# A change to a kernel

A Trainium2 kernel in Tile for eight cores. Each change is traced through the code before it is run; then its result is given, and at the end why.

## The inputs

From the reference program:

~~~python
D_MODEL = 1024
BATCH = 1
SEQ = 512
DEPTH = 1
CTX_LEN = 256
GRID_W = 64
NORM_EPS = 1e-6
A_GROUPS = 8
A_WIDTH = 1024
A_GW = A_WIDTH // A_GROUPS
A_CHUNK = 128
B_HEADS = 8
B_HEAD_DIM = 128
B_WIDTH = B_HEADS * B_HEAD_DIM
B_CHUNK = 64
SHORT_CONV = 3
D_FF = 2816
FFN_CONV = 3
OFF_K = 0
OFF_V = OFF_K + B_WIDTH
OFF_BA = OFF_V + B_WIDTH
OFF_Q = OFF_BA + 4 * B_HEADS
OFF_Z = OFF_Q + B_WIDTH
OFF_U = OFF_Z + B_WIDTH
OFF_AV = OFF_U + A_WIDTH
OFF_GA = OFF_AV + A_WIDTH
OFF_GB = OFF_GA + D_MODEL
IN_COLS = OFF_GB + D_MODEL
STATE_COLS = OFF_Q
kernel_name = 'hybrid_gmlp_gdn_dit_block'
_first_inputs = setup_float32
_narrow_inputs = setup_float32
~~~

The reference program's inputs, by name, type and shape, before any split over the cores:

~~~text
x: bfloat16 [1, 512, 1024]
c: bfloat16 [1, 1024]
ctx: bfloat16 [1, 256, 1024]
c_ctx: bfloat16 [1024]
w_mod: bfloat16 [1, 1024, 6144]
b_mod: bfloat16 [1, 6144]
norm1_g: bfloat16 [1, 1024]
w_in: bfloat16 [1, 1024, 8224]
conv_qkv: bfloat16 [1, 3, 3072]
a_log: bfloat16 [1, 2, 8]
dt_bias: bfloat16 [1, 2, 8]
onorm_g: bfloat16 [1, 128]
w_proj_b: bfloat16 [1, 1024, 1024]
a_ln_g: bfloat16 [1, 1024]
a_ln_b: bfloat16 [1, 1024]
a_ws: bfloat16 [1, 8, 128, 128]
a_bs: bfloat16 [1, 8, 128]
w_proj_a: bfloat16 [1, 1024, 1024]
w_out: bfloat16 [1, 1024, 1024]
norm2_g: bfloat16 [1, 1024]
w_up: bfloat16 [1, 1024, 5632]
ffn_conv_w: bfloat16 [1, 3, 2816]
ffn_conv_b: bfloat16 [1, 2816]
w_down: bfloat16 [1, 2816, 1024]
final_g: bfloat16 [1024]
~~~

## The kernel

This version passes the check below. Parts that the changes do not touch are left out, as marked.

~~~python
import numpy as np
import ml_dtypes
from concourse import mybir
import concourse.bass as bass
BF = mybir.dt.bfloat16
F32 = mybir.dt.float32
I32 = mybir.dt.int32
I16 = mybir.dt.int16
ALU = mybir.AluOpType
AF = mybir.ActivationFunctionType
G8 = [list(range(8))]
EPS = 1e-6
D = 1024
NB = 1056 + 1024
OFF_K, OFF_V, OFF_BA, OFF_Q = 0, 1024, 2048, 2080
OFF_Z, OFF_U, OFF_AV, OFF_GA = 3104, 4128, 5152, 6176
A8 = ("core_a", "core_b", "hbm")
LEVELS = [1, 2, 4, 8, 16, 32, 64]
def input_shard_spec():
    return {
        "x": (None, A8, None),
        "ctx": (None, A8, None),
# ... lines 23 to 38 left out
    def add(name, m):
        nonlocal pos
        cols[name] = (pos, pos + m.shape[1])
        pos += m.shape[1]
        mats.append(m.astype(np.float32))
# ... lines 44 to 58 left out
def kernel(tc, ins, outs):
    nc = tc.nc
    V, S, T, P = nc.vector, nc.scalar, nc.tensor, nc.gpsimd
# ... lines 62 to 66 left out
    ps = es.enter_context(tc.psum_pool(name="ps", bufs=1))
    es1 = ExitStack()
    eb = es1.enter_context(tc.sbuf_pool(name="eb", bufs=1))
    def bank(name, shape, dt=F32, tag="b"):
        return ps.tile(shape, dt, name=name, tag=tag, bufs={"b": 5, "f": 2, "a": 1}[tag])
    cur = [eb]
    def tile(name, shape, dt=BF, pool=None, tag=None):
        return (pool or cur[0]).tile(shape, dt, name=name, **({"tag": tag, "bufs": 1} if tag else {}))
# ... lines 75 to 77 left out
    def C(name):
        a, b = ccol[name]
        return cst[:, a:b]
# ... lines 81 to 88 left out
    def rows(eng, t, r0, ap, n=128):
        k = ap.shape[-1] // n
        eng.dma_start(out=t[r0 : r0 + k, 0:n], in_=ap.rearrange("o (k p) -> (o k) p", p=n))
# ... lines 92 to 103 left out
    dtb = tile("dtb", [128, 2])
    P.dma_start(out=alog[:], in_=ins["a_log"].rearrange("o d h -> o (d h)").broadcast_to([128, 2]))
    P.dma_start(out=dtb[:], in_=ins["dt_bias"].rearrange("o d h -> o (d h)").broadcast_to([128, 2]))
    cvp = tile("cvp", [3, 3, 128])
    P.dma_start(out=cvp[:], in_=ins["conv_qkv"][0].rearrange("t (w c) -> t w c", w=3)[:, :, bass.ds(pid * 128, 128)])
    nc.scalar.dma_start(out=cst[:, 256:], in_=ctab[:, 256:])
    def wslice(name, off, n=128):
        t = tile(name, [128, 8, n], tag=name)
        d = nc.sync.dma_start(out=t[:], in_=w_in[:, bass.ds(pid * n + off, n)].rearrange("(k p) f -> p k f", p=128))
        return t, d
# ... lines 114 to 130 left out
    def ld(eng, out_, in_):
        later.append(eng.dma_start(out=out_, in_=in_))
# ... lines 133 to 137 left out
    lnb = tile("lnb", [128, 128])
    ld(nc.sync, lnb[:], ins["a_ln_b"].broadcast_to([128, 128]))
    ong = tile("ong", [128, 128])
    ld(nc.sync, ong[:], ins["onorm_g"].broadcast_to([128, 128]))
    wm2 = tile("wm2", [128, 8, 512])
    ld(nc.sync, wm2[:], w_mod[:, bass.ds(pid * 512 + 2048, 512)].rearrange("(k p) f -> p k f", p=128))
# ... lines 144 to 151 left out
    def big(name, src, k, n, pool=None):
        t = tile(name, [128, k, n], pool=pool)
        for h in range(0, k, 2):
            later.append(nc.sync.dma_start(out=t[:, h : h + 2, :], in_=src[h * 128 : (h + 2) * 128, :].rearrange("(k p) f -> p k f", p=128)))
        return t
    wpa = big("wpa", ins["w_proj_a"][0], 8, 1024, sb)
    wpb = big("wpb", ins["w_proj_b"][0], 8, 1024, sb)
    wo = big("wo", ins["w_out"][0], 8, 1024, sb)
    xg = tile("xg", [128, 8, 8, 64], pool=sb)
    cg = tile("cg", [128, 8, 8, 32], pool=sb)
# ... lines 162 to 169 left out
    def open_cc(stack, tiles):
        ccx[0] = stack.enter_context(tc.collective(replica_groups=G8, shared_outs=[t[:] for t in tiles], sems=len(tiles)))
        ccx[1] = iter(ccx[0].sems)
    es2 = ExitStack()
    open_cc(es2, allout)
    def gather(dst, src, pat="R p f -> S p R f", rearr=False):
        cc = ccx[0]
        sem = next(ccx[1])
        inc = cc.remote_dma_broadcast_einops(dst, src, remote_sem=sem, **{"rearrange" if rearr else "repeat": pat})
        cc.wait_inc(sem, inc, acquire=[dst])
    def order(i_, j_, cls=mybir.DependencyClass.NoSync):
        tc.add_manual_dep(i_.ins, j_.ins.name, mybir.DependencyInfo(cls, mybir.DependencyReason.DATA), reason="order")
        return i_
    def nosync(i_, j_):
        return order(i_, j_)
    def sync(i_, j_):
        return order(i_, j_, mybir.DependencyClass.Sync)
    def warm(n, after):
        p = bank("warm", [128, 512], F32, "f")
        for _ in range(n):
            after = nosync(T.matmul(p[:], C("id"), cst[:, 0:512], start=True, stop=True), after)
        return after
    def rsqrt(x, shape, name):
        y = tile(name + "_y", shape, F32)
        t = tile(name + "_t", shape, F32)
        V.tensor_scalar(t[:].bitcast(I32), x.bitcast(I32), 1, None, ALU.logical_shift_right)
        V.tensor_scalar(y[:].bitcast(I32), t[:].bitcast(I32), -1, 0x5F3759DF, ALU.mult, ALU.add)
        for _ in range(2):
            V.scalar_tensor_tensor(t[:], x, -0.5, y[:], ALU.mult, ALU.mult)
            V.tensor_tensor(t[:], t[:], y[:], ALU.mult)
            V.scalar_tensor_tensor(y[:], t[:], 1.5, y[:], ALU.add, ALU.mult)
        return y
    pws = {}
    for nm_, e_ in (("m", -0.5), ("p", 0.5)):
        t_ = tile("pw" + nm_, [128, 1], F32, pool=sb)
        V.memset(t_[:], e_)
        pws[e_] = t_
    def power(x, shape, name, e, op0=None, s0=0.0):
        y = tile(name, shape, F32)
        if op0 is not None:
            P.tensor_scalar(y[:], x, s0, None, op0)
            x = y[:]
        return y, P.tensor_tensor(y[:], x, pws[e][0 : shape[0], 0:1].broadcast_to(shape), ALU.pow)
    sqj = tile("sqj", [96, D], tag="sqj")
    ssa = tile("ssa", [96, 2], F32)
    sq_i = S.activation(sqj[:, 0:512], xin[:, 0:512], AF.Square, accum_out=ssa[:, 0:1])
    V.tensor_tensor_reduce(sqj[:, 512:1024], xin[:, 512:1024], xin[:, 512:1024], 1.0, D * EPS, ALU.mult, ALU.add, ssa[:, 1:2])
    Yt = [[tile(f"Y{d}{l}", [128, 6, 128], pool=sb, tag=f"Y{d}{l}") for l in range(6)] for d in range(2)]
# ... lines 218 to 225 left out
    th = tile("cth", [128, 16], F32)
    nosync(S.activation(th[:], pT[:, 0:16], AF.Tanh, scale=0.5), sq_i)
    V.scalar_tensor_tensor(th[:], th[:], 1.0, pT[:, 0:16], ALU.add, ALU.mult)
    cT = tile("cT", [128, 8, 2], pool=sb)
    cT_i = V.tensor_scalar(cT[:].rearrange("p k v -> p v k"), th[:].rearrange("p (v k) -> p v k", v=2), 0.5, None, ALU.mult)
    ssx = tile("ssx", [96, 1], F32)
    ssx_i = nosync(V.tensor_scalar(ssx[:], ssa[:, 0:1], ssa[:, 1:2], 1.0 / D, ALU.add, ALU.mult), cT_i)
    rsx, rsx_i = power(ssx[:], [96, 1], "rsx", -0.5)
    nosync(rsx_i, zero_i)
    xn = tile("xn", [96, D], tag="xn")
    xn_i = V.tensor_scalar(xn[:, 0:512], xin[:, 0:512], rsx[:], None, ALU.mult)
# ... lines 237 to 241 left out
    pnp = bank("pnp", [128, 10], BF)
    nosync(T.transpose(pnp[:], prn[:, :], cst[0:10, 0:10]), m1_i)
    pN = tile("pN", [128, 10], F32)
    nosync(V.tensor_copy(pN[:], pnp[:]), xn_i)
    n1T, b1T = pN[:, 0:8], pN[:, 8:10]
    m1s = tile("m1s", [128, 2, 2], F32)
    V.tensor_tensor(m1s[:], m1p[:], b1T.unsqueeze(2).broadcast_to([128, 2, 2]), ALU.add)
    fl = lambda t: t[:].rearrange("p a b -> p (a b)")
    fl3 = lambda t: t[:].rearrange("p r a b -> p r (a b)")
    gather(m1g[:], fl(m1s))
    cxp = bank("cxp", [128, 8, 32], BF)
    for k in range(8):
# ... lines 254 to 259 left out
    A1 = tile("A1", [128, 8, 2], F32)
    V.scalar_tensor_tensor(A1[:], m1v[:, 8:16, :], 1.0, n1T.unsqueeze(2).broadcast_to([128, 8, 2]), ALU.add, ALU.mult)
    xts = tile("xts", [128, 8, 64])
    cts = tile("cts", [128, 8, 32])
    ctf = tile("ctf", [128, 8, 32], F32)
    bc = lambda ap, n: ap.broadcast_to([128, 8, n])
    V.tensor_tensor(ctf[:], cxp[:], bc(A1[:, :, 1:2], 32), ALU.mult)
    V.tensor_tensor(cts[:], ctf[:], bc(m1v[:, 0:8, 1:2], 32), ALU.add)
    gather(fl3(cg), fl(cts))
    gate = None
    for k in range(8):
# ... lines 271 to 274 left out
        pgate = ins_
    gather(fl3(xg), fl(xts))
    def pg(i_):
        tc.add_manual_dep(i_.ins, pgate.ins.name, mybir.DependencyInfo(mybir.DependencyClass.Sync, mybir.DependencyReason.DATA), reason="keep the queue free")
        return i_
    def tok_mm(outf, h, nt, w, after=None):
        for t in range(nt):
            for k in range(8):
                i_ = T.matmul(outf(t), h[:, k, 128 * t : 128 * t + 128], w[:, k, :], start=k == 0, stop=k == 7)
                if after is not None:
                    order(i_, after)
        return i_
    pe = [None]
    def pe_order(i_):
        if pe[0] is not None:
            order(i_, pe[0])
        pe[0] = i_
        return i_
    def mm(o, l, r, start, stop):
        return pe_order(T.matmul(o, l, r, start=start, stop=stop))
    def tr(o, i_):
        return pe_order(T.transpose(o, i_, C("id")))
    fills = []
    def fill(n):
        for _ in range(min(n, len(fills))):
            fills.pop(0)()
    hx = tile("hx", [128, 8, 512])
    hc = tile("hc", [128, 8, 256])
# ... lines 303 to 307 left out
    for l, d in yz[4:]:
        nosync(zero(l, d), hc_i)
    for k in range(8):
        hx_i = V.tensor_copy(hx[:, k, :].rearrange("p (r f) -> p r f", r=8), xg[:, :, k, :])
    wbs = tile("wbs", [128, 8, 4])
    pg(P.tensor_copy(wbs[:].unsqueeze(3), wba[:].rearrange("p k (c h) -> p k c h", h=8)[:, :, :, bass.ds(pid, 1)]))
    cvtp = bank("cvtp", [128, 3, 4], BF, "f")
    cvT = tile("cvT", [128, 3, 3], F32)
    dg = tile("dg", [128, 9, 128])
    def proj_c(w, h, n, tag):
        st = {}
        def go(k):
            if k == 0:
                st["p"] = bank("pj", [128, n], F32, tag)
            mm(st["p"][:].rearrange("p (r f) -> p r f", r=8), w[:, k, :], h[:, :, k, :], k == 0, k == 7)
            if k == 7:
                st["r"] = eb.tile([128, n], BF, name="cvr", tag=f"cvr{n}", bufs=2)
                st["i"] = S.activation(st["r"][:], st["p"][:], AF.Copy)
        return st, [lambda k=k: go(k) for k in range(8)]
    def conv_c(st, wi, n, dst, tag, after=None):
        s2 = {}
        def go(k):
            r = st["r"]
            if k == 0:
                s2["y"] = bank("cv", [128, n], F32, tag)
            y = s2["y"]
            if k == 0:
                mm(y[:], dg[:, 3 * wi + 1, :], r[:], True, False)
            elif k == 1:
                mm(y[:, 1:n], dg[:, 3 * wi, :], r[:, 0 : n - 1], False, False)
            else:
                mm(y[:, 0 : n - 1], dg[:, 3 * wi + 2, :], r[:, 1:n], False, True)
                u = eb.tile([128, n], BF, name="cvu", tag=f"cvu{n}", bufs=2)
                t_ = s2["t"] = S.activation(u[:], y[:], AF.Tanh, scale=0.5)
                if after is not None:
                    nosync(t_, after[0])
                s2["v"] = V.scalar_tensor_tensor(dst, u[:], 1.0, y[:], ALU.add, ALU.mult)
        return s2, [lambda k=k: go(k) for k in range(3)]
    def run(ts):
        for t_ in ts:
            t_()
    def toks(src, n, nm, tag, evac):
        st = {}
        def go(t):
            if t == 0:
                st["tp"] = bank("tp" + nm, [128, n, 128], BF, tag)
            tr(st["tp"][:, t, :], src[:, t * 128 : (t + 1) * 128])
            if t == n - 1:
                evac(st["tp"])
        return [lambda t=t: go(t) for t in range(n)]
    def proj_tm(w, tag, st):
        def go(t, k):
            if t == 0 and k == 0:
                st["p"] = bank("pt", [128, 4, 128], F32, tag)
            st["i"] = mm(st["p"][:, t, :], hx[:, k, 128 * t : 128 * t + 128], w[:, k, :], k == 0, k == 7)
        return [lambda t=t, k=k: go(t, k) for t in range(4) for k in range(8)]
    def proj_cm(w, j0, tag, done):
        st = {}
        def go(b, k):
            if b == 0 and k == 0:
                st["p"] = bank("pu", [128, 512], F32, tag)
            mm(st["p"][:, 256 * b : 256 * b + 256].rearrange("p (r f) -> p r f", r=4), w[:, k, j0 : j0 + 128], xg[:, 4 * b : 4 * b + 4, k, :], k == 0, k == 7)
            if b == 1 and k == 7:
                done(st["p"])
        return [lambda b=b, k=k: go(b, k) for b in range(2) for k in range(8)]
    kT = tile("kT", [128, 768])
    qT = tile("qT", [128, 512])
    vT = tile("vT", [128, 768])
    st_kc, t_kc = proj_c(wk, cg, 256, "b")
    st_kx, t_kx = proj_c(wk, xg, 512, "b")
    pe[0] = warm_i
    run(t_kc)
    for k in range(3):
        pe_order(T.transpose(cvtp[:, k, 0:3], cvp[:, k, :], cst[0:3, 0:3]))
    V.tensor_copy(cvT[:], cvtp[:, :, 0:3])
    for i in range(9):
        i_ = V.tensor_scalar(dg[:, i, :], C("id"), cvT[:, i // 3, i % 3 : i % 3 + 1], None, ALU.mult)
        if i > 2:
            order(i_, hx_i)
    run(conv_c(st_kc, 0, 256, kT[:, 0:256], "b")[1])
    xrp = bank("xrp", [128, 8, 64], BF, "b")
    xrp_0 = None
    for k in range(8):
        i_ = pe_order(T.transpose(xrp[:, k, :], xin[0:64, k * 128 : (k + 1) * 128], cst[0:64, 0:64]))
        xrp_0 = xrp_0 or i_
    xT = tile("xT", [128, 8, 64], pool=sb)
    xrp_c = V.tensor_copy(xT[:], xrp[:])
    run(t_kx)
    kcv, t_ = conv_c(st_kx, 0, 512, kT[:, 256:768], "b")
    run(t_)
    bap = bank("bap", [128, 6, 4])
    for t in range(6):
        for k in range(8):
            src = hc[:, k, 128 * t : 128 * t + 128] if t < 2 else hx[:, k, 128 * t - 256 : 128 * t - 128]
            mm(bap[:, t, :], src, wbs[:, k, :], k == 0, k == 7)
    za = tile("za", [128, 6, 2], F32)
    V.tensor_tensor(za[:], bap[:, :, 2:4], dtb[:].unsqueeze(1).broadcast_to([128, 6, 2]), ALU.add)
    zab = tile("zab", [128, 6, 2], F32)
    zab_i = V.scalar_tensor_tensor(zab[:], za[:], -1.0, za[:], ALU.mult, ALU.min)
    tb = tile("tb", [128, 6, 2], F32)
    tb_i = S.activation(tb[:], bap[:, :, 0:2], AF.Tanh, scale=0.5)
    S.activation(zab[:], zab[:], AF.Exp)
    eal = tile("eal", [128, 2], F32)
    nosync(S.activation(eal[:], alog[:], AF.Exp), pgate)
    zln = tile("zln", [128, 6, 2], F32)
    ln_i = nosync(S.activation(zln[:], zab[:], AF.Ln, bias=1.0), kcv["t"])
    nosync(ln_i, tb_i)
    lexp_i = nosync(S.activation(one1[:], one1[:], AF.Exp), ln_i)
    sq = tile("rksq", [128, 6, 128], tag="rksq")
    order(V.tensor_tensor(sq[:].rearrange("p t f -> p (t f)"), kT[:], kT[:], ALU.mult), zab_i)
    beta = tile("beta", [128, 2, 6], F32)
    V.tensor_scalar(beta[:].rearrange("p d t -> p t d"), tb[:], -0.5, -0.5, ALU.mult, ALU.add)
    av = {}
    t_av = proj_tm(wav, "a", av)
    run(t_av[0:16])
    ssp = bank("rkssp", [128, 6])
    for t in range(6):
        mm(ssp[:, t : t + 1], sq[:, t, :], C("ones")[:, 0:1], True, True)
    kss = tile("rkss", [128, 6], F32)
    V.tensor_scalar(kss[:], ssp[:], 4 * EPS, None, ALU.add)
    rk2 = tile("rk2", [128, 6], F32)
    V.reciprocal(rk2[:], kss[:])
    njs = tile("njs", [128, 2, 6], F32)
    V.tensor_tensor(njs[:], beta[:], rk2[:].unsqueeze(1).broadcast_to([128, 2, 6]), ALU.mult)
    kk = []
    for t0, n in ((0, 4), (4, 2)):
        b_ = bank("kk", [128, n, 128])
        for t in range(n):
            c = slice((t0 + t) * 128, (t0 + t + 1) * 128)
            mm(b_[:, t, :], kT[:, c], kT[:, c], True, True)
        kk.append(b_)
    kkj = tile("kkj", [128, 2, 6, 128], tag="kkj")
    kj = lambda d, a, n: njs[:, d, a : a + n].unsqueeze(2).broadcast_to([128, n, 128])
    ka_i = V.tensor_tensor(kkj[:, 0, 0:4, :], kk[0][:], kj(0, 0, 4), ALU.mult)
    kb_i = V.tensor_tensor(kkj[:, 0, 4:6, :], kk[1][:], kj(0, 4, 2), ALU.mult)
    V.scalar_tensor_tensor(zln[:], za[:], 0.0, zln[:], ALU.max, ALU.add)
    g = tile("g", [128, 2, 6], F32)
    g_i = V.scalar_tensor_tensor(
        g[:].rearrange("p d t -> p t d"), zln[:], -1.0, eal[:].unsqueeze(1).broadcast_to([128, 6, 2]), ALU.mult, ALU.mult
    )
    for i_ in (ka_i, kb_i):
        nosync(i_, g_i)
    st_vc, t_vc = proj_c(wv, cg, 256, "f")
    st_vx, t_vx = proj_c(wv, xg, 512, "f")
    run(t_vc)
    gt = tile("gt", [128, 2, 6, 128], tag="gt")
    E = tile("E", [128, 2, 6, 128])
# ... lines 455 to 465 left out
    gl = tile("gl", [128, 12])
    nosync(P.tensor_copy(gh[:], gf), gtp_i)
    gl_i = P.tensor_tensor(gl[:], gf, gh[:], ALU.subtract)
    qk4 = tile("qk4", [128, 6], F32)
    nosync(P.tensor_scalar(qk4[:], kss[:], 0.25, None, ALU.mult), gl_i)
    irk, _ = power(qk4[:], [128, 6], "irk", 0.5)
    for d in range(2):
        e0 = bank("e0", [128, 2, 128])
        st = C("sb" if d else "sf")
        mm(e0[:], st, gt[:, d, 0:2, :], True, True)
        S.activation(E[:, d, 0:2, :], e0[:], AF.Exp)
        e1 = bank("e1", [128, 4, 128])
        mm(e1[:], C("id"), C("nb" if d else "nf").unsqueeze(1).broadcast_to([128, 4, 128]), True, False)
        mm(e1[:], st, gt[:, d, 2:6, :], False, True)
        e_i = S.activation(E[:, d, 2:6, :], e1[:], AF.Exp)
        if d == 0:
            run(t_av[16:24])
    for t in (4, 5):
        nosync(S.activation(kkj[:, 1, t, :], kk[1][:, t - 4, :], AF.Copy, scale=njs[:, 1, t : t + 1]), e_i)
    for i_ in (ka_i, kb_i):
        nosync(i_, gtv_i)
    order(V.tensor_tensor(kkj[:, 1, 0:4, :], kk[0][:], kj(1, 0, 4), ALU.mult), gtv_i)
    cup = bank("cup", [128, 36])
    for o, m_, a, n in ((0, "tf", 0, 6), (6, "tb", 6, 6), (12, "sf", 0, 6), (18, "sb", 6, 6), (24, "ones", 0, 12)):
        mm(cup[:, o : o + n], C(m_), gh[:, a : a + n], True, False)
        mm(cup[:, o : o + n], C(m_), gl[:, a : a + n], False, True)
    ex = tile("ex", [128, 3, 2, 6], F32)
    ex_i = S.activation(ex[:].rearrange("p a d t -> p (a d t)"), cup[:], AF.Exp)
    nosync(ex_i, e_i)
    MT = tile("MT", [128, 2, 6, 128])
    for d in range(2):
# ... lines 497 to 502 left out
    P.tensor_tensor(jx[:], js[:], ex[:, 1], ALU.mult)
    run(t_av[24:32])
    va = tile("va", [128, 4, 128])
    lst = tile("lst", [128, 2, 4], F32)
    for t in range(4):
        g_i = S.activation(va[:, t, :], av["p"][:, t, :], AF.Gelu_apprx_tanh, accum_out=lst[:, 0, t : t + 1])
        nosync(g_i, ex_i)
    gelu_i = [g_i]
    Ti = [tile(f"Ti{d}", [128, 6, 128]) for d in range(2)]
    Ri = [tile(f"Ri{d}", [128, 6, 128]) for d in range(2)]
    idb = C("id").unsqueeze(1).broadcast_to([128, 6, 128])
    for d in range(2):
        nosync(P.tensor_copy(Ti[d][:], idb), hc_i)
        nosync(P.tensor_copy(Ri[d][:], idb), hc_i)
    def half(ap, hi, s):
        v = ap.rearrange("p m (b h s) -> p m b h s", h=2, s=s)
        return v[:, :, :, 1 if hi else 0, :]
    def wide(ap, s):
        return ap.rearrange("p (b s) -> p b s", s=s).unsqueeze(1).broadcast_to([128, 6, 64 // s, s])
    chains = {}
    def chained(key, i_):
        if key in chains:
            order(i_, chains[key])
        chains[key] = i_
        return i_
    def first_level(d):
        tcol = half(Ti[d][:], d == 1, 1)
        yp = bank("yp", [128, 6, 64, 1])
        for m in range(6):
            mm(yp[:, m], MT[:, d, m, :], tcol[:, m], True, True)
        chained("v", V.copy_predicated(tcol, wide(C(f"{'mb' if d else 'mf'}1").bitcast(I16), 1), yp[:]))
    def first_r(d):
        rcol, msk = half(Ri[d][:], d == 0, 1), C(f"{'mf' if d else 'mb'}1")
        if d:
            return chained("v", V.copy_predicated(rcol, wide(msk.bitcast(I16), 1), half(MT[:, d], d == 0, 1)))
        r1 = tile(f"r1{d}", [128, 6, 64, 1])
        P.tensor_tensor(r1[:], half(MT[:, d], d == 0, 1), wide(msk, 1), ALU.mult)
        return P.tensor_tensor(rcol, rcol, r1[:], ALU.add)
    Ys = {}
    def step_y(d, s):
        Y = Yt[d][LEVELS.index(s) - 1]
        tcol = half(Ti[d][:], d == 1, s)
        yp = bank("yp", [128, 6, 64 // s, s])
        for m in range(6):
            mm(yp[:, m], MT[:, d, m, :], tcol[:, m], True, True)
        chained("v", V.tensor_tensor(half(Y[:], d == 1, s), yp[:], wide(C(f"{'mb' if d else 'mf'}{s}"), s), ALU.mult))
        Ys[d] = Y
    pend = {}
    def pre_z(d, s):
        if s < 64:
            tcol = half(Ti[d][:], d == 1, s)
            zp = pend["z", d] = bank("zp", [128, 6, 64 // s, s])
            if d:
                mm(zp[:], C("id"), tcol, True, False)
    def step_z(d, s):
        if s == 64:
            return
        tcol, yc = half(Ti[d][:], d == 1, s), half(Ys[d][:], d == 1, s)
        zp = pend["z", d]
        for m in range(6):
            mm(zp[:, m], Ri[d][:, m, :], yc[:, m], d == 0, d == 0 or m == 5)
        if d:
            chained("s", S.copy(tcol, zp[:]))
        else:
            chained("v", V.tensor_tensor(tcol, tcol, zp[:], ALU.add))
    def step_w(d, s):
        rcol = half(Ri[d][:], d == 0, s)
        wp = bank("wp", [128, 6, 64 // s, s])
        if d:
            mm(wp[:], C("id"), rcol, True, False)
        for m in range(6):
            mm(wp[:, m], Ys[d][:, m, :], rcol[:, m], d == 0, d == 0 or m == 5)
        if d:
            chained("s", S.copy(rcol, wp[:]))
        else:
            chained("v", V.tensor_tensor(rcol, rcol, wp[:], ALU.add))
# ... lines 579 to 584 left out
    QK = tile("QK", [128, 2, 4, 128], tag="xn")
    QKj = tile("QKj", [128, 2, 4, 128])
    qss = tile("rqss", [128, 4], F32)
    rq2 = tile("rq2", [128, 4], F32)
    col = lambda ap, n: ap.unsqueeze(2).broadcast_to([128, n, 128])
    def ev_k(tp):
        S.copy(ktok[:], tp[:])
        for d in range(2):
            nosync(P.tensor_tensor(nkg[:, d], ktok[:], col(nex[:, d], 6), ALU.mult), r0_i)
        for d in range(2):
            P.tensor_tensor(kd[:, d], ktok[:], col(jx[:, d], 6), ALU.mult)
    def ev_v(tp):
        for t in range(6):
            S.activation(vs[:, t, :], tp[:, t, :], AF.Copy, scale=irk[:, t : t + 1])
    def ev_q(tp):
        S.copy(qtok[:], tp[:])
        for d in range(2):
            P.tensor_tensor(qg[:, d], qtok[:], col(ex[:, 0, d, 2:6], 4), ALU.mult)
    qn = {}
    def q_norm(t):
        if t == 0:
            sq = tile("rqsq", [128, 4, 128])
            V.tensor_tensor(sq[:].rearrange("p t f -> p (t f)"), qT[:], qT[:], ALU.mult)
            qn["sq"], qn["p"] = sq, bank("rqssp", [128, 4], F32, "f")
        mm(qn["p"][:, t : t + 1], qn["sq"][:, t, :], C("ones")[:, 0:1], True, True)
        if t == 3:
            V.tensor_scalar(qss[:], qn["p"][:], 4 * EPS, None, ALU.add)
            V.tensor_scalar(rq2[:], qss[:], 16384.0 * EPS, None, ALU.mult)
    def qk_mm(t):
        if t == 0:
            qn["k"] = bank("qk", [128, 4, 128], F32, "f")
        mm(qn["k"][:, t, :], kT[:, (t + 2) * 128 : (t + 3) * 128], qT[:, t * 128 : (t + 1) * 128], True, True)
    def qk_done(d):
        for t in range(4):
            S.activation(QKj[:, d, t, :], qn["k"][:, t, :], AF.Copy, scale=js[:, d, t + 2 : t + 3])
        P.tensor_tensor(QK[:, d], QKj[:, d], E[:, d, 2:6, :], ALU.mult)
    st_q, t_q = proj_c(wq, xg, 512, "f")
    lt = {}
    awT = tile("awT", [128, 128])
    pB = tile("pB", [128, 34], F32, pool=sb)
    sc = tile("sc", [128, 128])
    def mix_a():
        p = bank("awp", [128, 128], BF, "f")
        tr(p[:], aw[:])
        S.copy(awT[:], p[:])
    def mix_b():
        p = bank("scp", [128, 128], F32, "f")
        mm(p[:], lnb[:], awT[:], True, False)
        mm(p[:], C("ones")[0:1, :], absr[:], False, True)
        S.copy(sc[:], p[:])
    def late_a():
        p = bank("prbp", [128, 34], BF, "f")
        pe_order(T.transpose(p[:, 0:21], prb[:], cst[0:21, 0:21]))
        for j in range(3):
            pe_order(T.transpose(p[:, 22 + 4 * j : 26 + 4 * j], ffp[:, j * 128 : (j + 1) * 128], cst[0:4, 0:4]))
        S.copy(pB[:, 0:21], p[:, 0:21])
        S.copy(pB[:, 22:34], p[:, 22:34])
    zs_ = {}
    t_z = proj_tm(wz, "a", zs_)
    zz = tile("zz", [128, 4, 128])
    zt = tile("zt", [128, 4, 128])
    def z_done():
        p = zs_["p"]
        S.activation(zt[:], p[:], AF.Tanh, scale=0.5)
        V.scalar_tensor_tensor(zz[:].rearrange("p t f -> p (t f)"), zt[:].rearrange("p t f -> p (t f)"), 1.0, p[:].rearrange("p t f -> p (t f)"), ALU.add, ALU.mult)
        P.tensor_tensor(zz[:], zz[:], ong[:].unsqueeze(1).broadcast_to([128, 4, 128]), ALU.mult)
    def zf(n):
        return [t_z.pop(0) for _ in range(n)]
    fills += t_vx[4:] + t_q
    fills += toks(kT, 6, "k", "f", ev_k)
    fills += conv_c(st_vc, 1, 256, vT[:, 0:256], "f", gelu_i)[1]
    fills += zf(3)
    fills += conv_c(st_vx, 1, 512, vT[:, 256:768], "f", gelu_i)[1]
    fills += zf(4)
    fills += conv_c(st_q, 2, 512, qT[:], "f", gelu_i)[1]
    fills += zf(8)
    fills += toks(vT, 6, "v", "f", ev_v)
    fills += zf(6)
    fills += toks(qT, 4, "q", "f", ev_q)
    fills += zf(4)
    fills += [lambda t=t: q_norm(t) for t in range(4)]
    fills += [mix_a]
    fills += zf(7)
    fills += [lambda t=t: qk_mm(t) for t in range(4)]
    first_level(0)
    r0_i = first_r(0)
    run(t_vx[:4])
    first_level(1)
    fill(2)
    step_y(0, 2)
    first_r(1)
    fill(2)
    step_y(1, 2)
    fill(2)
    for n_, s in enumerate(LEVELS[1:]):
        pre_z(0, s)
        pre_z(1, s)
        step_z(0, s)
        fill(1)
        step_w(0, s)
        fill(2)
        step_z(1, s)
        fill(2)
        if s < 64:
            step_y(0, 2 * s)
        fill(2)
        step_w(1, s)
        fill(2)
        if s < 64:
            step_y(1, 2 * s)
        fill(3)
        if n_ == 0:
            vsq = tile("vsq", [128, 128])
            for t in range(4):
                S.activation(vsq[:], va[:, t, :], AF.Square, accum_out=lst[:, 1, t : t + 1])
            gather(lsg[:], fl(lst))
    uT = tile("uT", [128, 512])
    gs = tile("gs", [128, 2, 512], tag="wk")
    t_u = proj_cm(wu, 0, "f", lambda p: S.activation(uT[:], p[:], AF.Gelu_apprx_tanh))
    def g_done(p, j):
        S.activation(gs[:, j, :], p[:], AF.Tanh, scale=0.5)
        gather(gag[j][:], gs[:, j, :], "R p (S f) -> S p R f", True)
    t_g = [t_ for j in range(2) for t_ in proj_cm(wg, j * 128, "f", lambda p, j=j: g_done(p, j))]
    A2 = tile("A2", [128, 8], F32, pool=sb)
    vln = tile("vln", [128, 4, 128])
    us = tile("us", [128, 4, 128])
    m2v = m2g[:].rearrange("p r j -> p (r j)")
    def late_m(j):
        if j == 0:
            lt["m"] = bank("m2p", [128, 4], F32, "f")
        for k in range(8):
            mm(lt["m"][:, j : j + 1], wm2[:, k, j * 128 : (j + 1) * 128], cT[:, k, 0:1], k == 0, k == 7)
    def late_done():
        m2s = tile("m2s", [128, 4], F32)
        V.tensor_tensor(m2s[:], lt["m"][:], pB[:, 16:20], ALU.add)
        gather(m2g[:], m2s[:])
        V.scalar_tensor_tensor(A2[:], m2v[:, 16:24], 1.0, pB[:, 0:8], ALU.add, ALU.mult)
    def ln_stats():
        lsum = tile("lsum", [128, 8], F32)
        V.tensor_reduce(lsum[:], lsg[:].rearrange("p r f -> p f r"), axis=mybir.AxisListType.X, op=ALU.add)
        V.tensor_scalar(lsum[:], lsum[:], 1.0 / D, None, ALU.mult)
        lvar = tile("lvar", [128, 4], F32)
        P.tensor_tensor(lvar[:], lsum[:, 0:4], lsum[:, 0:4], ALU.mult)
        P.tensor_tensor(lvar[:], lsum[:, 4:8], lvar[:], ALU.subtract)
        lrs, _ = power(lvar[:], [128, 4], "lrs", -0.5, ALU.add, EPS)
        for t in range(4):
            V.tensor_scalar(vln[:, t, :], va[:, t, :], lsum[:, t : t + 1], lrs[:, t : t + 1], ALU.subtract, ALU.mult)
    def mix_c():
        p = bank("smp", [128, 4, 128], F32, "f")
        for t in range(4):
            mm(p[:, t, :], vln[:, t, :], awT[:], True, True)
        V.scalar_tensor_tensor(us[:], p[:], pB[:, 20:21], sc[:].unsqueeze(1).broadcast_to([128, 4, 128]), ALU.mult, ALU.add)
        V.tensor_tensor(us[:].rearrange("p t f -> p (t f)"), us[:].rearrange("p t f -> p (t f)"), uT[:], ALU.mult)
        gather(usg[:], us[:].rearrange("p t f -> p (t f)"), "R p (S f) -> S p R f", True)
    WU = tile("WU", [128, 2, 6, 256])
    AT = tile("AT", [128, 2, 6, 128], tag="gt")
    GT = tile("GT", [128, 2, 4, 128], tag="sqj")
    St = tile("St", [128, 2, 6, 128], tag="kkj")
    orders = ([0, 1, 2, 3, 4, 5], [1, 0, 5, 4, 3, 2])
    def wu_part(i):
        for d in range(2):
            m0 = min(orders[d][i], orders[d][i + 1])
            wu_p = bank("wup", [128, 2, 256])
            for e in range(2):
                mm(wu_p[:, e, 0:128], Ri[d][:, m0 + e, :], nkg[:, d, m0 + e, :], True, True)
                mm(wu_p[:, e, 128:256], Ri[d][:, m0 + e, :], vs[:, m0 + e, :], True, True)
            (S.copy if d else V.tensor_copy)(WU[:, d, m0 : m0 + 2, :], wu_p[:])
    def at_part(i):
        if not 0 < i < 5:
            return
        for d in range(2):
            m = orders[d][i]
            ap_ = bank("atp", [128, 128])
            mm(ap_[:], WU[:, d, m, 0:128], kd[:, d, m, :], True, True)
            V.scalar_tensor_tensor(AT[:, d, m, :], C("id"), ex[:, 2, d, m : m + 1], ap_[:], ALU.mult, ALU.add)
    def st_part(i):
        for d in range(2):
            m = orders[d][i]
            sp = bank("sp", [128, 128])
            mm(sp[:], kd[:, d, m, :], WU[:, d, m, 128:256], True, i == 0)
            if i > 0:
                mm(sp[:], AT[:, d, m, :], St[:, d, m, :], False, True)
            nxt = orders[d][i + 1]
            (S.copy if d else V.tensor_copy)(St[:, d, nxt, :], sp[:])
    def gt_part(i):
        for d in range(2):
            m = orders[d][i]
            gp = bank("gtp", [128, 128])
            mm(gp[:], qg[:, d, m - 2, :], C("id"), True, False)
            mm(gp[:], WU[:, d, m, 0:128], QK[:, d, m - 2, :], False, True)
            S.copy(GT[:, d, m - 2, :], gp[:])
    so = tile("so", [128, 4], F32)
    osq = tile("osq", [128, 2, 128])
    on = tile("on", [128, 4, 128])
    ops = {}
    def out_part(t):
        op = ops[t] = bank("op", [128, 128])
        mm(op[:], QK[:, 0, t, :], WU[:, 0, t + 2, 128:256], True, False)
        mm(op[:], QK[:, 1, t, :], WU[:, 1, t + 2, 128:256], False, False)
        mm(op[:], GT[:, 0, t, :], St[:, 0, t + 2, :], False, False)
        mm(op[:], GT[:, 1, t, :], St[:, 1, t + 2, :], False, True)
        S.activation(osq[:, t % 2], op[:], AF.Square, accum_out=so[:, t : t + 1])
        V.tensor_tensor(on[:, t, :], op[:], zz[:, t, :], ALU.mult)
    fill(len(fills))
    wu_part(0)
    qk_done(0)
    qk_done(1)
    wu_part(2)
    at_part(1)
    st_part(0)
    wu_part(4)
    st_part(1)
    z_done()
    fills += [mix_b] + t_u[:8] + [late_a] + t_u[8:] + [mix_c] + t_g
    at_part(2)
    fill(5)
    ln_stats()
    st_part(2)
    at_part(3)
    gt_part(3)
    fill(5)
    st_part(3)
    at_part(4)
    gt_part(4)
    fill(6)
    st_part(4)
    out_part(1)
    out_part(2)
    gt_part(2)
    gt_part(5)
    fill(4)
    out_part(0)
    out_part(3)
    for j in range(4):
        late_m(j)
    om = tile("om", [128, 4], F32)
    P.tensor_tensor(om[:, 1:3], so[:, 1:3], rq2[:, 1:3], ALU.add)
    ors = tile("ors", [128, 4], F32)
    P.tensor_tensor(ors[:, 1:3], om[:, 1:3], pws[-0.5][:, 0:1].broadcast_to([128, 2]), ALU.pow)
    om3, so3, rq3, or3 = [t_[:, 0:4:3] for t_ in (om, so, rq2, ors)]
    P.tensor_tensor(om3, so3, rq3, ALU.add)
    P.tensor_tensor(or3, om3, pws[-0.5][:, 0:1].broadcast_to([128, 2]), ALU.pow)
    dgo = tile("dgo", [128, 4, 128])
    for t in (1, 2, 0, 3):
        V.tensor_scalar(dgo[:, t, :], C("id"), ors[:, t : t + 1], 64.0 * 128.0**-0.5, ALU.mult, ALU.mult)
    fill(6)
    otp = bank("otp", [128, 512])
    for t in (1, 2, 0, 3):
        mm(otp[:, t * 128 : t * 128 + 128], on[:, t, :], dgo[:, t, :], True, True)
    oT = tile("oT", [128, 512])
    S.copy(oT[:, 0:256], otp[:, 0:256])
    S.copy(oT[:, 256:512], otp[:, 256:512])
    late_done()
    gather(og[:], oT[:], "R p (S f) -> S p R f", True)
    fill(len(fills))
    wu_src = ins["w_up"][0].rearrange("(k p) f -> p k f", p=128)
    yts = [(d, l) for l in range(6) for d in range(2)]
    def ytile(i_, name, shape):
        return tile(name, shape, pool=sb, tag="Y%d%d" % yts[i_])
    wup = [[], []]
    for e in range(2):
        for i in range(4):
            t_ = ytile(4 * e + i, f"wup{e}{i}", [128, 2, 352])
            nc.sync.dma_start(out=t_[:], in_=wu_src[:, 2 * i : 2 * i + 2, bass.ds(pid * 352 + 2816 * e, 352)])
            wup[e].append(t_)
    wdt = []
    for i in range(4):
        t_ = ytile(8 + i, f"wd{i}", [128, 3, 256])
        c = slice(256 * i, 256 * i + 256)
        nc.sync.dma_start(out=t_[:, 0:2, :], in_=ins["w_down"][0][0:256, c].rearrange("(k p) f -> p k f", p=128))
        nc.sync.dma_start(out=t_[0:96, 2, :], in_=ins["w_down"][0][256:352, c])
        wdt.append(t_)
    wupk = lambda e, k, a, n: wup[e][k // 2][:, k % 2, a : a + n]
    def proj64(w, src, tag):
        p = bank("p64", [128, 8, 64], F32, tag)
        for c in range(8):
            for k in range(8):
                mm(p[:, c, :], w[:, k, c * 128 : (c + 1) * 128], src[:, k, :], k == 0, k == 7)
        return p
    yap = proj64(wpa, usg, "f")
    mixa = tile("mixa", [128, 8, 64], pool=sb)
    mixa_i = V.scalar_tensor_tensor(mixa[:], gag[0][:], 1.0, yap[:], ALU.add, ALU.mult)
    es2.close()
    es1.close()
    lb = es.enter_context(tc.sbuf_pool(name="lb", bufs=1, reuse_waits="tile"))
    cur[0] = lb
    later.clear()
    mixb = tile("mixb", [128, 8, 64])
    x1 = tile("x1", [128, 8, 64], F32)
    xa = tile("xa", [128, 8, 64])
    q2 = tile("n2q", [128, 8, 64])
    act = [tile(f"act{h}", [128, 3, 256]) for h in range(2)]
    zpart = [tile(f"zpart{h}", [128, 8, 256]) for h in range(2)]
    h2g = [tile(f"h2g{i}", [128, 8, 4, 64]) for i in range(2)]
    zg = [tile(f"zg{h}", [128, 8, 8, 32]) for h in range(2)]
    fin = [tile(f"fin{h}", [32, 8, D]) for h in range(2)]
    r2g = tile("r2g", [128, 8, 64], F32)
    open_cc(es, h2g + [r2g] + zg + fin)
    hv = [slice(0, 4), slice(4, 8)]
    def proj64h(w, src, h):
        p = bank("p64", [128, 4, 64])
        for c in range(4):
            for k in range(8):
                mm(p[:, c, :], w[:, k, (4 * h + c) * 128 : (4 * h + c + 1) * 128], src[:, k, :], k == 0, k == 7)
        return p
    for h in range(2):
        p = proj64h(wpb, og, h)
        V.scalar_tensor_tensor(mixb[:, hv[h]], gag[1][:, hv[h]], 1.0, p[:], ALU.add, ALU.mult)
        V.tensor_tensor(mixb[:, hv[h]], mixa[:, hv[h]], mixb[:, hv[h]], ALU.add)
    sh2 = tile("sh2", [128, 8])
    V.tensor_copy(sh2[:], m2v[:, 8:16])
    cab = tile("cab", [128, 2, 3], F32)
    V.memset(cab[:], 0.0)
    cap = bank("cap", [128, 2, 3], F32, "f")
    for e in range(2):
        for j in range(3):
            n = 128 if j < 2 else 96
            for k in range(8):
                mm(cap[0:n, e, j : j + 1], wupk(e, k, j * 128, n), sh2[:, k : k + 1], k == 0, k == 7)
    for h in range(2):
        p = proj64h(wo, mixb, h)
        V.scalar_tensor_tensor(x1[:, hv[h]], p[:], 0.5, m2v[:, hv[h]].unsqueeze(2).broadcast_to([128, 4, 64]), ALU.mult, ALU.mult)
        V.tensor_tensor(x1[:, hv[h]], x1[:, hv[h]], xT[:, hv[h]], ALU.add)
        xa_i = V.tensor_tensor(xa[:, hv[h]], x1[:, hv[h]], A2[:, hv[h]].unsqueeze(2).broadcast_to([128, 4, 64]), ALU.mult)
        gather(fl3(h2g[h]), xa[:, hv[h], :].rearrange("p a b -> p (a b)"))
        S.activation(q2[:, hv[h]], x1[:, hv[h]], AF.Square)
    pp = bank("n2p", [128, 64])
    for k in range(8):
        n2_i = mm(pp[:], C("ones"), q2[:, k, :], k == 0, k == 7)
    n2m = tile("n2m", [128, 64], F32)
    n2m_i = V.tensor_scalar(n2m[:], pp[:], 1.0 / D, EPS, ALU.mult, ALU.add)
    r2 = rsqrt(n2m[:], [128, 64], "n2")
    gather(r2g[:], r2[:])
    V.tensor_copy(cab[:, :, 0:2], cap[:, :, 0:2])
    V.tensor_copy(cab[0:96, :, 2:3], cap[0:96, :, 2:3])
    pv = pB[:, 22:34].rearrange("p (j t) -> p j t", t=4)
    ca = cab[:, 0, :]
    aB = tile("aB", [128, 3], F32)
    V.tensor_tensor(aB[:], pv[:, :, 0], pv[:, :, 1], ALU.add)
    V.tensor_tensor(aB[:], aB[:], pv[:, :, 2], ALU.add)
    V.tensor_tensor(aB[:], aB[:], ca, ALU.mult)
    V.tensor_tensor(aB[:], aB[:], pv[:, :, 3], ALU.add)
    aE = tile("aE", [128, 2, 3], F32)
    for h in range(2):
        V.scalar_tensor_tensor(aE[:, h, :], pv[:, :, 2 * h], -1.0, ca, ALU.mult, ALU.mult)
    for h in range(2):
        b0 = 31 * h
        for j in range(3):
            n = 128 if j < 2 else 96
            pa = bank("fa", [128, 8, 33])
            for k in range(8):
                T.matmul(pa[0:n], wupk(0, k, j * 128, n), h2g[k // 4][:, :, k % 4, b0 : b0 + 33], start=k == 0, stop=k == 7)
            pb = bank("fb", [128, 8, 32])
            for k in range(8):
                T.matmul(pb[0:n], wupk(1, k, j * 128, n), h2g[k // 4][:, :, k % 4, 32 * h : 32 * h + 32], start=k == 0, stop=k == 7)
            u = lb.tile([128, 8, 33], F32, name="fa_u", tag="fa_u", bufs=2)
            V.tensor_tensor(u[0:n], pa[0:n], r2g[0:n, :, b0 : b0 + 33], ALU.mult)
            a = lb.tile([128, 8, 32], F32, name="fa_s", tag="fa_s", bufs=2)
            cw = [pv[0:n, j, t : t + 1] for t in range(4)]
            S.activation(a[0:n], u[0:n, :, h : h + 32], AF.Identity, scale=cw[1], bias=aB[0:n, j : j + 1])
            if h == 0:
                V.scalar_tensor_tensor(a[0:n, :, 1:32], u[0:n, :, 0:31], cw[0], a[0:n, :, 1:32], ALU.mult, ALU.add)
                V.scalar_tensor_tensor(a[0:n], u[0:n, :, 1:33], cw[2], a[0:n], ALU.mult, ALU.add)
                ed = a[0:n, :, 0:1]
            else:
                V.scalar_tensor_tensor(a[0:n], u[0:n, :, 0:32], cw[0], a[0:n], ALU.mult, ALU.add)
                V.scalar_tensor_tensor(a[0:n, :, 0:31], u[0:n, :, 2:33], cw[2], a[0:n, :, 0:31], ALU.mult, ALU.add)
                ed = a[0:n, :, 31:32]
            V.tensor_scalar(ed, ed, aE[0:n, h, j : j + 1], None, ALU.add)
            ga = lb.tile([128, 256], BF, name="ga", tag="ga", bufs=2)
            S.activation(ga[0:n], a[0:n].rearrange("p r f -> p (r f)"), AF.Gelu_apprx_tanh)
            bb = lb.tile([128, 8, 32], F32, name="fb_s", tag="fb_s", bufs=2)
            V.tensor_tensor(bb[0:n], pb[0:n], r2g[0:n, :, 32 * h : 32 * h + 32], ALU.mult)
            bf = bb[0:n].rearrange("p r f -> p (r f)")
            if h == 1 and j == 2:
                V.scalar_tensor_tensor(act[h][0:n, j, :], bf, cab[0:n, 1, j : j + 1], ga[0:n], ALU.add, ALU.mult)
            else:
                P.tensor_scalar(bf, bf, cab[0:n, 1, j : j + 1], None, ALU.add)
                P.tensor_tensor(act[h][0:n, j, :], bf, ga[0:n], ALU.mult)
    for h in range(2):
        for c in range(8):
            dp = bank("dp", [128, 256])
            for j in range(3):
                n = 128 if j < 2 else 96
                T.matmul(dp[:], wdt[c // 2][0:n, j, c % 2 * 128 : c % 2 * 128 + 128], act[h][0:n, j, :], start=j == 0, stop=j == 2)
            if c % 2:
                S.activation(zpart[h][:, c, :], dp[:], AF.Copy, scale=m2v[:, 24 + c : 25 + c])
            else:
                V.tensor_scalar(zpart[h][:, c, :], dp[:], m2v[:, 24 + c : 25 + c], None, ALU.mult)
        gather(zg[h][:], zpart[h][:], "R p c (S f) -> S p R c f", True)
    for h in range(2):
        t0 = slice(32 * h, 32 * h + 32)
        zs = bank("zs", [128, 8, 32], F32, "f")
        for r in range(8):
            T.matmul(zs[:], C("id"), zg[h][:, r], start=r == 0, stop=r == 7)
        x2 = tile(f"x2{h}", [128, 8, 32], F32)
        V.tensor_tensor(x2[:], zs[:], x1[:, :, t0], ALU.add)
        q3 = tile(f"q3{h}", [128, 8, 32])
        S.activation(q3[:], x2[:], AF.Square)
        xo = tile(f"xo{h}", [128, 8, 32])
        V.tensor_tensor(xo[:], x2[:], pB[:, 8:16].unsqueeze(2).broadcast_to([128, 8, 32]), ALU.mult)
        s3 = bank("s3", [32, 1], F32, "f")
        for k in range(8):
# ... lines 988 to 996 left out
        fo_i = S.activation(fo[:, 4:8], fps[1][:], AF.Copy, scale=r3[:])
        gather(fin[h][:], fo[:].rearrange("p a b -> p (a b)"))
    for h in range(2):
        o_i = nc.sync.dma_start(out=out[0].rearrange("(r h p) d -> h p r d", h=2, p=32)[h], in_=fin[h][:])
# ... lines 1001 to 1003 left out
~~~

## The check

Each version is built for the chip and then run in the instruction-level simulator with its race detector on. The run must end, and the outputs must be finite and agree with the reference within bounds. A version can fail by a data race, a semaphore race, a deadlock, NaN or inf, wrong values, a read of memory that it has not written, or a refusal by the build. The simulator fills memory that was never written with NaN and refuses most reads of bytes that still belong to an earlier tile. Tile gives a tile its slot at its first write; tiles of one tag take their slots in the order in which the code first writes them, while other ready work may be reordered; a deadlock over slots is found when the kernel is built.

## Change 1, to the kernel above

~~~diff
--- before.py
+++ after.py
@@ -393,8 +393,6 @@
     xT = tile("xT", [128, 8, 64], pool=sb)
     xrp_c = V.tensor_copy(xT[:], xrp[:])
     run(t_kx)
-    kcv, t_ = conv_c(st_kx, 0, 512, kT[:, 256:768], "b")
-    run(t_)
     bap = bank("bap", [128, 6, 4])
     for t in range(6):
         for k in range(8):
@@ -406,7 +404,11 @@
     zab_i = V.scalar_tensor_tensor(zab[:], za[:], -1.0, za[:], ALU.mult, ALU.min)
     tb = tile("tb", [128, 6, 2], F32)
     tb_i = S.activation(tb[:], bap[:, :, 0:2], AF.Tanh, scale=0.5)
-    S.activation(zab[:], zab[:], AF.Exp)
+    ze_i = S.activation(zab[:], zab[:], AF.Exp)
+    kcv, t_ = conv_c(st_kx, 0, 512, kT[:, 256:768], "b")
+    run(t_)
+    nosync(kcv["t"], ze_i)
+    order(kcv["v"], zab_i)
     eal = tile("eal", [128, 2], F32)
     nosync(S.activation(eal[:], alog[:], AF.Exp), pgate)
     zln = tile("zln", [128, 6, 2], F32)
@@ -655,16 +657,16 @@
     fills += conv_c(st_vc, 1, 256, vT[:, 0:256], "f", gelu_i)[1]
     fills += zf(3)
     fills += conv_c(st_vx, 1, 512, vT[:, 256:768], "f", gelu_i)[1]
-    fills += zf(4)
+    fills += zf(2)
     fills += conv_c(st_q, 2, 512, qT[:], "f", gelu_i)[1]
-    fills += zf(8)
+    fills += zf(3)
     fills += toks(vT, 6, "v", "f", ev_v)
-    fills += zf(6)
+    fills += zf(2)
     fills += toks(qT, 4, "q", "f", ev_q)
-    fills += zf(4)
+    fills += zf(2)
     fills += [lambda t=t: q_norm(t) for t in range(4)]
     fills += [mix_a]
-    fills += zf(7)
+    fills += zf(2)
     fills += [lambda t=t: qk_mm(t) for t in range(4)]
     first_level(0)
     r0_i = first_r(0)
@@ -689,10 +691,10 @@
             step_y(0, 2 * s)
         fill(2)
         step_w(1, s)
-        fill(2)
+        fill(1)
         if s < 64:
             step_y(1, 2 * s)
-        fill(3)
+        fill(2)
         if n_ == 0:
             vsq = tile("vsq", [128, 128])
             for t in range(4):
@@ -711,7 +713,7 @@
     m2v = m2g[:].rearrange("p r j -> p (r j)")
     def late_m(j):
         if j == 0:
-            lt["m"] = bank("m2p", [128, 4], F32, "f")
+            lt["m"] = bank("m2p", [128, 4], F32, "a")
         for k in range(8):
             mm(lt["m"][:, j : j + 1], wm2[:, k, j * 128 : (j + 1) * 128], cT[:, k, 0:1], k == 0, k == 7)
     def late_done():
@@ -786,32 +788,33 @@
         S.activation(osq[:, t % 2], op[:], AF.Square, accum_out=so[:, t : t + 1])
         V.tensor_tensor(on[:, t, :], op[:], zz[:, t, :], ALU.mult)
     fill(len(fills))
+    fills += t_z + [z_done, mix_b, late_a] + t_u + [mix_c] + t_g
     wu_part(0)
-    qk_done(0)
-    qk_done(1)
+    fill(3)
     wu_part(2)
     at_part(1)
     st_part(0)
+    qk_done(0)
     wu_part(4)
     st_part(1)
-    z_done()
-    fills += [mix_b] + t_u[:8] + [late_a] + t_u[8:] + [mix_c] + t_g
+    qk_done(1)
+    fill(3)
     at_part(2)
     fill(5)
     ln_stats()
     st_part(2)
     at_part(3)
     gt_part(3)
+    gt_part(2)
     fill(5)
     st_part(3)
     at_part(4)
     gt_part(4)
-    fill(6)
+    gt_part(5)
+    fill(5)
     st_part(4)
     out_part(1)
     out_part(2)
-    gt_part(2)
-    gt_part(5)
     fill(4)
     out_part(0)
     out_part(3)
@@ -875,12 +878,20 @@
     q2 = tile("n2q", [128, 8, 64])
     act = [tile(f"act{h}", [128, 3, 256]) for h in range(2)]
     zpart = [tile(f"zpart{h}", [128, 8, 256]) for h in range(2)]
-    h2g = [tile(f"h2g{i}", [128, 8, 4, 64]) for i in range(2)]
+    h2g = [tile(f"h2g{i}", [128, 8, 2, 64]) for i in range(4)]
     zg = [tile(f"zg{h}", [128, 8, 8, 32]) for h in range(2)]
     fin = [tile(f"fin{h}", [32, 8, D]) for h in range(2)]
     r2g = tile("r2g", [128, 8, 64], F32)
     open_cc(es, h2g + [r2g] + zg + fin)
     hv = [slice(0, 4), slice(4, 8)]
+    sh2 = tile("sh2", [128, 8])
+    V.tensor_copy(sh2[:], m2v[:, 8:16])
+    gH = tile("gH", [128, 8], F32)
+    V.tensor_scalar(gH[:], m2v[:, 0:8], 0.5, None, ALU.mult)
+    gA = tile("gA", [128, 8], F32)
+    V.tensor_tensor(gA[:], gH[:], A2[:], ALU.mult)
+    xA = tile("xA", [128, 8, 64], F32)
+    P.tensor_tensor(xA[:], xT[:], A2[:].unsqueeze(2).broadcast_to([128, 8, 64]), ALU.mult)
     def proj64h(w, src, h):
         p = bank("p64", [128, 4, 64])
         for c in range(4):
@@ -891,8 +902,18 @@
         p = proj64h(wpb, og, h)
         V.scalar_tensor_tensor(mixb[:, hv[h]], gag[1][:, hv[h]], 1.0, p[:], ALU.add, ALU.mult)
         V.tensor_tensor(mixb[:, hv[h]], mixa[:, hv[h]], mixb[:, hv[h]], ALU.add)
-    sh2 = tile("sh2", [128, 8])
-    V.tensor_copy(sh2[:], m2v[:, 8:16])
+    for h in range(4):
+        p = bank("p64q", [128, 2, 64])
+        ks = (2 * h, 2 * h + 1)
+        for k2 in ks:
+            for k in range(8):
+                mm(p[:, k2 % 2, :], wo[:, k, k2 * 128 : (k2 + 1) * 128], mixb[:, k, :], k == 0, k == 7)
+        for k2 in ks:
+            V.scalar_tensor_tensor(xa[:, k2, :], p[:, k2 % 2, :], gA[:, k2 : k2 + 1], xA[:, k2, :], ALU.mult, ALU.add)
+        gather(fl3(h2g[h]), xa[:, 2 * h : 2 * h + 2, :].rearrange("p a b -> p (a b)"))
+        for k2 in ks:
+            V.scalar_tensor_tensor(x1[:, k2, :], p[:, k2 % 2, :], gH[:, k2 : k2 + 1], xT[:, k2, :], ALU.mult, ALU.add)
+        S.activation(q2[:, 2 * h : 2 * h + 2], x1[:, 2 * h : 2 * h + 2], AF.Square)
     cab = tile("cab", [128, 2, 3], F32)
     V.memset(cab[:], 0.0)
     cap = bank("cap", [128, 2, 3], F32, "f")
@@ -901,13 +922,6 @@
             n = 128 if j < 2 else 96
             for k in range(8):
                 mm(cap[0:n, e, j : j + 1], wupk(e, k, j * 128, n), sh2[:, k : k + 1], k == 0, k == 7)
-    for h in range(2):
-        p = proj64h(wo, mixb, h)
-        V.scalar_tensor_tensor(x1[:, hv[h]], p[:], 0.5, m2v[:, hv[h]].unsqueeze(2).broadcast_to([128, 4, 64]), ALU.mult, ALU.mult)
-        V.tensor_tensor(x1[:, hv[h]], x1[:, hv[h]], xT[:, hv[h]], ALU.add)
-        xa_i = V.tensor_tensor(xa[:, hv[h]], x1[:, hv[h]], A2[:, hv[h]].unsqueeze(2).broadcast_to([128, 4, 64]), ALU.mult)
-        gather(fl3(h2g[h]), xa[:, hv[h], :].rearrange("p a b -> p (a b)"))
-        S.activation(q2[:, hv[h]], x1[:, hv[h]], AF.Square)
     pp = bank("n2p", [128, 64])
     for k in range(8):
         n2_i = mm(pp[:], C("ones"), q2[:, k, :], k == 0, k == 7)
@@ -933,10 +947,10 @@
             n = 128 if j < 2 else 96
             pa = bank("fa", [128, 8, 33])
             for k in range(8):
-                T.matmul(pa[0:n], wupk(0, k, j * 128, n), h2g[k // 4][:, :, k % 4, b0 : b0 + 33], start=k == 0, stop=k == 7)
+                T.matmul(pa[0:n], wupk(0, k, j * 128, n), h2g[k // 2][:, :, k % 2, b0 : b0 + 33], start=k == 0, stop=k == 7)
             pb = bank("fb", [128, 8, 32])
             for k in range(8):
-                T.matmul(pb[0:n], wupk(1, k, j * 128, n), h2g[k // 4][:, :, k % 4, 32 * h : 32 * h + 32], start=k == 0, stop=k == 7)
+                T.matmul(pb[0:n], wupk(1, k, j * 128, n), h2g[k // 2][:, :, k % 2, 32 * h : 32 * h + 32], start=k == 0, stop=k == 7)
             u = lb.tile([128, 8, 33], F32, name="fa_u", tag="fa_u", bufs=2)
             V.tensor_tensor(u[0:n], pa[0:n], r2g[0:n, :, b0 : b0 + 33], ALU.mult)
             a = lb.tile([128, 8, 32], F32, name="fa_s", tag="fa_s", bufs=2)
~~~

### Trace

1. Hunks in diff order.
   - Key conv: `conv_c(st_kx, ...)` moves behind the `bap` matmuls and the `zab` Exp, with two new order edges. It uses tag "b", `cvu512` and `kT[:, 256:768]`.
   - Fill list: the `zf` counts become 3, 2, 3, 2, 2, 2. The loop fills shrink by two per level.
   - `m2p` moves from tag "f" (2 banks) to "a" (1 bank).
   - State section: the leftover `t_z`, `z_done` and `late_a` become fills. `qk_done`, `gt_part(2)` and `gt_part(5)` move.
   - Late pool: `h2g` becomes four `[128, 8, 2, 64]` tiles. `gH`, `gA` and `xA` are new, and `sh2` moves up.
   - `wo` projection: four quarters in `p64q`, with fused V instructions. The old block after `cap` is removed.
   - FFN: the index becomes `h2g[k // 2][:, :, k % 2, ...]`.

2. Do the new edges of the key conv close a cycle? `ze_i` needs `zab_i`, which needs `za`, then `bap` and `dtb`. The `bap` matmuls read `hc`, `hx` and `wbs`, never `kT`. The PE chain is now t_kx, bap, conv. `nosync(kcv["t"], ze_i)` joins two Scalar instructions and `order(kcv["v"], zab_i)` two Vector ones, each later one behind an earlier one. `ln_i` still follows `kcv["t"]` and `tb_i`. `sq` reads all of `kT` and is traced after the conv's write. The graph stays acyclic.

3. Banks of tag "b" there, five slots: pj(kc), cv(kc), xrp, pj(kx), bap, then cv(kx). The sixth first write reuses the slot of pj(kc), whose only reader is the Copy into `cvr`. That reader waits on no later PE work. The two-slot `cvr512` and `cvu512` tiles keep the order kx, vx, q.

4. Fill arithmetic. Length: 4 + 8 + 6 + 3 + 3 + 3 + 2 + 3 + 3 + 6 + 2 + 4 + 2 + 4 + 1 + 2 + 4 = 60. Pops: 6 before the loop, then 1+2+2+2+1+2 = 10 on each of 6 levels, so 66 are offered. After level 0, 16 are popped; after s=8, 36; in the last level the list empties. The `min(n, len(fills))` bound covers the surplus. Everything through `qk_mm(3)` is issued before `wu_part(0)`. `vs` needs `ev_v` (41st) and `qg` needs `ev_q` (47th), so both have writers before their readers.

5. `zf` takes 14 of the 32 `t_z` entries, leaving 18. Could the interrupted group lose its sum? The pause is after t=1, k=5, and the next call is `mm(..., k == 0, k == 7)` with k=6, so no start. The Trainium skill says a start clears bits over its own bank only; tag "a" has one bank, and no other "a" tile is first-written until `late_m(0)`. The partial sum survives. The later starts at t=2 and t=3 clear bits of finished columns, not their data.

6. Is `z_done` traced before `out_part(1)` reads `zz`? New list: 18 `t_z`, `z_done` as 19th, `mix_b` 20th, `late_a` 21st, 16 `t_u` to 37, `mix_c` 38th, then `t_g`. Pops before `st_part(4)`: 3+3+5+5+5 = 21. So `zz` and `pB` have writers before `out_part(1)`. The next `fill(4)` takes t_u 0 to 3, then `late_m` runs.

7. Tag "a": the sequence is `pt`(av), `pt`(z), `m2p`. `m2p` waits for the two readers in `z_done`, whose inputs are PE instructions already ahead in the chain. Its own reader, `late_done`, reads `pB[:, 16:20]`, written by `late_a`. There is no slot cycle. `m2p` columns are groups run one after another.

8. Tag "f" with two slots: `qk` is held until `qk_done(1)`, now after `st_part(1)`. Only 6 `t_z` entries, none allocating "f", are popped up to `fill(3)` after it; the next "f" tile is in `mix_b`, the 20th. Both `qk_done` calls are traced by then. During `late_m` a `pu` tile is open in "f", harmlessly since `m2p` has left that tag.

9. Gather order: `mix_c` (38th) now comes after `late_done` and `gather(og...)`, since only 25 + 6 = 31 are popped by then. Each gather takes its own semaphore by `next(ccx[1])`, on every core in the same order. `oT` and `m2s` depend on nothing in `mix_c`. `usg` is traced before `proj64(wpa, usg, "f")` through `fill(len(fills))`. The first-collective count is unchanged.

10. State reads. `gt_part(2)` gives m=2 (d=0) and m=5 (d=1); `gt_part(3)` gives 3 and 4; `gt_part(4)` gives 4 and 3; `gt_part(5)` gives 5 and 2. All `WU` pairs come from `wu_part(0, 2, 4)`. `out_part(1)` reads GT at m=3 in both directions (parts 3 and 4), `St[:, 0, 3]` from `st_part(2)` and `St[:, 1, 3]` from `st_part(3)`. `out_part(0)` reads GT from parts 2 and 5 and `St[:, 1, 2]` from `st_part(4)`. `QK` has both directions written before `gt_part(3)`. No read precedes its write. `QK` shares its slot only with `xn`, a much older tile.

11. Late pool space: `h2g` was 2 x 4096 B per partition and is now 4 x 2048 B. Added are `xA` at 2048 B and `gH`, `gA` at 32 B each. The growth is small, and the full total cannot be formed from the printed lines.

12. Second collective: outputs are 4 + 1 + 2 + 2 = 9, so `sems` is 9. Gathers are h2g x4, r2g, zg x2, fin x2 = 9, so the iterator is neither short nor shared. Shapes: `fl3(h2g[h])` is [128, 8, 128] and the source slice of `xa` is [128, 128]. Quarter h=3 covers columns 6 and 7. The later quarters write other columns of `xa`, not bytes a DMA is reading.

13. New operands. `P.tensor_tensor(xA, xT, A2...)` has only SBUF operands, so GpSimd touches no PSUM. `scalar_tensor_tensor(xa, p, gA column, xA)` has one PSUM tensor, one SBUF tensor and a [128, 1] fp32 pointer scalar; the Trainium skill's PSUM page allows one PSUM tensor input. Writers: `m2v`, `A2` and `xT` are written earlier; `xT` and `A2` explicitly use pool `sb`, which outlives `es1.close()`. `m2g` is allocated in left-out lines, but the old code also read it after that close.

14. Values: the old `x1` is 0.5·p·m2 + xT, with `xa` = x1·A2. The new `xa` is p·(0.5·m2·A2) + xT·A2, the same in fp32 up to rounding. `x1` uses `gH` = 0.5·m2. `q2` still covers all eight columns before `pp`.

15. `p64q`: h=0 fills columns 0 and 1, h=2 fills 4 and 5 as slots 0 and 1. The second start clears bits only, and group 0 is complete. V alone reads the bank, and Scalar reads `x1` in SBUF, so no two readers collide there. PE-write against V-read is a tile dependency. Seven short "b" tiles through five slots are each released by V.

16. The removed block leaves `xa_i` undefined. No printed line reads it; lines 988 to 996 and 1001 to 1003 are not visible. `sh2` is written before the `cap` matmuls. The FFN indices for k = 0, 3, 7 are tiles 0, 1, 3 with inner 0, 1, 1, matching the gathered quarters.

17. Weighing: no step found a fault. The riskiest new access is `m2p` taking the single "a" bank behind the delayed z accumulation. It is closed by `z_done` being the 19th fill of the 25 popped before `late_m(0)`. The remaining risk lies in unseen lines and space. The forecast is that the version passes.

Verdict before the run: it passes the check (chance of passing: 86 in 100).

### Result

The version passed the check.

## Why change 1 passed

A near version deadlocked:

~~~text
concourse.bass_interp.DeadlockException: Deadlock detected!
Tile prbp_1317 (needed by I-1318, InstMatmult from kernel.py::639) is waiting for a slot of tag 'f' of pool 'ps' (bufs=2); all of that tag's slots are held by m2p_1270, pu_1228.
If the tiles on a line above must be live at the same time, raise bufs= for their tag or give some of them another tag.
Core 0, ins I-1319, InstMatmult from kernel.py::641 deadlocked waiting for instruction I-1318, InstMatmult from kernel.py::639 to start in instruction I-1319
Core 0, ins I-1320, InstMatmult from kernel.py::641 deadlocked waiting for instruction I-1318, InstMatmult from kernel.py::639 to start in instruction I-1320
[cut]
~~~

From that version to this one:

~~~diff
--- before.py
+++ after.py
@@ -714,5 +714,5 @@
     def late_m(j):
         if j == 0:
-            lt["m"] = bank("m2p", [128, 4], F32, "f")
+            lt["m"] = bank("m2p", [128, 4], F32, "a")
         for k in range(8):
             mm(lt["m"][:, j : j + 1], wm2[:, k, j * 128 : (j + 1) * 128], cT[:, k, 0:1], k == 0, k == 7)
@@ -789,5 +789,5 @@
         V.tensor_tensor(on[:, t, :], op[:], zz[:, t, :], ALU.mult)
     fill(len(fills))
-    fills += t_z + [z_done, mix_b] + t_u[:8] + [late_a] + t_u[8:] + [mix_c] + t_g
+    fills += t_z + [z_done, mix_b, late_a] + t_u + [mix_c] + t_g
     wu_part(0)
     fill(3)
~~~

The easiest place to break was tag "f", with two slots, around `late_m`. In the near version `late_a` sat behind `t_u[:8]`: 18 `t_z`, `z_done`, `mix_b`, eight `t_u`, then `late_a` as 29th. Only 3+3+5+5+5+4 = 25 fills are popped before `late_m(0)`, so five `t_u` had opened `pu`, and `m2p` took the other "f" slot. The next `fill(6)` reached `late_a`, whose `prbp` also wants "f". The message says exactly this: `prbp_1317` waits, slots held by `m2p_1270` and `pu_1228`. `pu` is freed only by its `uT` activation after all 16 `t_u`, and the last eight stand behind `late_a` in the `pe_order` chain. `m2p` is freed by `late_done`, which reads `pB[:, 16:20]`, written by `late_a` itself.

The version that passed puts `late_a` at 21st, before any `pu` is open, and gives `m2p` tag "a", whose slot `z_done` (19th) has released. From the code each edit alone would break this cycle; neither alone was run. The kernel before the change kept `m2p` in "f", but there `late_a` was 10th and 5+5 fills were popped well before `late_m`.

The deciding rule, drawn from the holders that the message names and from the order of the code: a tile cannot take a slot whose holders are released only by work behind it.

On a chip. No chip run of this version is shown, and a pass in the simulator leaves that open.

The trace in hindsight. The forecast was right. Steps 6 to 8 decided it: `late_a` is 21st of the 25 fills popped before `late_m(0)`, `z_done` is 19th, and `m2p` no longer occupies "f" while `pu` is open. The pass settles those doubts, and the near run shows the cycle they exclude. Recounted: 60 list entries, 66 pops offered, 14 `zf` entries, 18 left, 38th for `mix_c`, 9 gathers for 9 outputs. Step 1 is false on two points: it says that the leftover `t_z` and `late_a` become fills, but all 32 `t_z` entries already stood in the fill list before the change, and so did `late_a`, as 10th entry of its list; they only move. Nothing later in the trace rests on that. Step 7 closes its cycle on `late_a` having written `pB`, without naming the loop through `prbp`. Steps 11, 13 and 16 rested partly on left-out lines: the pool total, the allocation of `m2g`, and any unseen use of `xa_i`.

To carry over. When instructions are interleaved through a fill list, count which entry is reached at each fixed allocation, and check that a tag's slots are never all held by tiles each released only by work that itself needs a slot of that tag, is queued behind an entry that does, or reads what such an entry writes.
